# Two-layer conditioned transformer trunk with gated linear and two local attentions

A Trainium2 kernel in Tile, and a series of changes to it. Each change is traced through the code, then its result is given.

The kernel runs two layers over 384 tokens: a mixer with gated linear, sliding-window and neighbourhood attention, then an MLP. `run` walks a list of units, loading weights four units ahead, splitting them into high and low parts two units ahead, and accumulating TensorE matmuls in PSUM. After each mixer unit `step` advances the first entries of `tasks`, which are generators for normalisation and attention, and `after` and `drain` make some of them wait for others. The framework derives every semaphore from the order in which the code issues its accesses, and each tag of a pool shares a fixed number of slots, such as three for `pbx`, four for `t2` and six for `t3`.

## The inputs

The reference program's inputs, by name, type and shape:

~~~text
x_prompt: float32 [1, 128, 1024]
x_sample: float32 [1, 256, 1024]
state_gla: float32 [1, 2, 2, 4, 64, 128]
cache_swa_k: float32 [1, 2, 128, 2, 64]
cache_swa_v: float32 [1, 2, 128, 2, 64]
cache_na_k: float32 [1, 2, 128, 8, 64]
cache_na_v: float32 [1, 2, 128, 8, 64]
c: float32 [1, 1024]
c_ctx: float32 [1024]
w_mod: float32 [2, 1024, 6144]
b_mod: float32 [2, 6144]
norm1: float32 [2, 1024]
norm2: float32 [2, 1024]
w_in: float32 [2, 1024, 6944]
w_a2_f: float32 [2, 16, 256]
b_a_f: float32 [2, 256]
w_a2_b: float32 [2, 16, 256]
b_a_b: float32 [2, 256]
gla_onorm: float32 [2, 128]
qn_swa: float32 [2, 64]
kn_swa: float32 [2, 64]
sink_swa: float32 [2, 8]
qn_na: float32 [2, 64]
kn_na: float32 [2, 64]
rpb_na: float32 [2, 8, 15, 31]
w_pa: float32 [2, 512, 1024]
w_pb: float32 [2, 512, 1024]
w_pc: float32 [2, 512, 1024]
w_o: float32 [2, 1024, 1024]
w_fc1: float32 [2, 1024, 4096]
w_fc2: float32 [2, 4096, 1024]
~~~

## The kernel

This version passes the check below. Parts that the changes do not touch are left out, as marked.

~~~python
from contextlib import ExitStack
import numpy as np
import concourse.bass as bass
import concourse.tile as tile
from concourse import mybir
from concourse._compat import with_exitstack
F32 = mybir.dt.float32
F32R = mybir.dt.float32r
U8 = mybir.dt.uint8
I32 = mybir.dt.int32
AF = mybir.ActivationFunctionType
ALU = mybir.AluOpType
AX = mybir.AxisListType
D = 1024
KT = 8
T = 384
DEPTH = 2
HID = 4096
EPS = 1e-6
BIG = 1.0e30
LEVELS = (64, 32, 16, 8, 4, 2, 1)
OFF = dict(aq=0, ak=256, av=512, ar=1024, al=1536, bq=1568, bk=2080, bv=2208, cq=2336, ck=2848, cv=3360)
GOFF = dict(a=3872, b=4896, c=5920)
CONDS = ((0, slice(0, 128)), (1, slice(128, 384)))
_PAR = [("c", 16)]
# ... lines 26 to 28 left out
PAR = {}
# ... lines 30 to 33 left out
NPAR = _o
@with_exitstack
def trunk_kernel(ctx: ExitStack, tc: tile.TileContext, A: dict):
    nc = tc.nc
    PSUM = bass.MemoryType.PSUM
    pers = ctx.enter_context(tc.tile_pool(name="pers", bufs=1))
    wpool = ctx.enter_context(tc.tile_pool(name="wpool", bufs=3))
    small = ctx.enter_context(tc.tile_pool(name="small", bufs=4))
    npool = ctx.enter_context(tc.tile_pool(name="npool", bufs=1))
    pmm = ctx.enter_context(tc.tile_pool(name="pmm", bufs=4, space=PSUM))
    pbx = ctx.enter_context(tc.tile_pool(name="pbx", bufs=3, space=PSUM))
    pmd = ctx.enter_context(tc.tile_pool(name="pmd", bufs=1, space=PSUM))
    dram = ctx.enter_context(tc.tile_pool(name="dram", bufs=1, space=bass.MemoryType.DRAM))
    def act(out, in_, func=AF.Copy, **kw):
        nc.scalar.activation(out=out, in_=in_, func=func, **kw)
    def tt(out, a, b, op):
        nc.vector.tensor_tensor(out=out, in0=a, in1=b, op=op)
    def stt(out, a, s, b, op0, op1):
        nc.vector.scalar_tensor_tensor(out=out, in0=a, scalar=s, in1=b, op0=op0, op1=op1)
    def ts(out, a, s1, op0, s2=None, op1=None):
        if op1 is None:
            nc.vector.tensor_scalar(out, a, s1, None, op0=op0)
        else:
            nc.vector.tensor_scalar(out, a, s1, s2, op0=op0, op1=op1)
    def mm(out, lhsT, rhs, start=True, stop=True):
        nc.tensor.matmul(out, lhsT, rhs, start=start, stop=stop)
    def mid(ap, n):
        p, m = ap.shape
        return ap.rearrange("p (o m) -> p o m", o=1).to_broadcast([p, n, m])
    def last(ap, n):
        p, m = ap.shape
        return ap.rearrange("p (m o) -> p m o", o=1).to_broadcast([p, m, n])
    def load(name, shape, dt=F32):
        t = pers.tile(shape, dt, name=name)
        nc.sync.dma_start(out=t, in_=A[name])
        return t
    par = load("par", [128, NPAR])
    ident = load("ident", [128, 128])
    def P(n):
        return par[:, PAR[n]]
    xt = {}
    def alloc_x(ct):
        return pers.tile([128, T], F32, tag=f"x{ct}", name=f"x{ct}")
    xdram = dram.tile([D, T], F32, name="xdram")
    def load_x(ct, src):
        xt[ct] = alloc_x(ct)
        nc.sync.dma_start(out=xt[ct], in_=src[ct * 128:(ct + 1) * 128, :])
    for ct in range(KT):
        load_x(ct, A["x"])
    ones = pers.tile([128, 256], F32, name="ones")
    nc.vector.memset(ones, 1.0)
    sT = pers.tile([128, KT, 32], F32, name="sT")
    nc.gpsimd.memset(sT, 0.0)
    th = small.tile([128, 16], F32, tag="s16", name="th")
# ... lines 88 to 91 left out
    def late_consts():
        consts["swam"] = load("swam", [128, 2, T])
        for name, shape in (("lvl", [128, len(LEVELS) * 128]), ("colok", [128, 64])):
            r = wpool.tile([128, 1024], F32, tag="raw", name="mraw", bufs=NRAW)[:, :shape[1]]
            nc.sync.dma_start(out=r, in_=A[name])
            consts[name] = pers.tile(shape, U8, name=name)
# ... lines 98 to 101 left out
        for i in range(2):
            t_ = pers.tile([128, 640], F32, name=f"tb{i}")
# ... lines 104 to 106 left out
    def rstd(ss, n, inv):
        xe = small.tile([128, 16], F32, tag="rx", name="rx")[:, :n]
        y = small.tile([128, 16], F32, tag="ry", name="ry")[:, :n]
        t = small.tile([128, 16], F32, tag="rt", name="rt")[:, :n]
# ... lines 111 to 118 left out
    class Unit:
        alloc = None
        pre = None
        def __init__(self, srcs, comp, split=True, needs=()):
            self.srcs, self.comp, self.split, self.needs = srcs, comp, split, needs
        def load(self):
            if self.alloc:
                self.raw = self.alloc()
            else:
                self.raw = wpool.tile([128, 1024], F32, tag="raw", name="raw", bufs=NRAW)
            for dst, src in self.srcs:
                nc.sync.dma_start(out=dst(self.raw), in_=src)
        def cut(self):
            if not self.split:
                return
            self.hi = wpool.tile([128, 1024], F32R, tag="whi", name="whi", bufs=NHI)
            self.lo = wpool.tile([128, 1024], F32R, tag="wlo", name="wlo", bufs=NHI)
            n = self.n
            act(self.hi[:, :n], self.raw[:, :n])
            tt(self.lo[:, :n], self.raw[:, :n], self.hi[:, :n], ALU.subtract)
    units = []
    def add_unit(srcs, comp, n=1024, split=True, needs=()):
        u = Unit(srcs, comp, split, needs)
        u.n = n
        units.append(u)
    modcol = [pers.tile([128, 48, 2], F32, name=f"modcol{l}") for l in range(DEPTH)]
    a1 = [pers.tile([128, KT, 2], F32, name=f"a1_{l}") for l in range(DEPTH)]
    a2 = [pers.tile([128, KT, 2], F32, name=f"a2_{l}") for l in range(DEPTH)]
    g1 = [pers.tile([128, KT, 2], F32, name=f"g1_{l}") for l in range(DEPTH)]
    mdst = {}
    def mod_cols(l, acc, n, pt, dst, bias):
        for i in range(n):
            nc.tensor.transpose(pt[:, i, :], acc[:, i * 128:(i + 1) * 128], ident)
        v = pt.rearrange("p n (j r) -> p n r j", j=4)[:, :, 0:2, :]
        nc.vector.tensor_reduce(out=dst, in_=v, axis=AX.X, op=ALU.add)
        tt(dst, dst, last(bias, 2), ALU.add)
    def mod_units(l, cc, acc_alloc, raw_alloc=None):
        w = A["w_mod"][l].rearrange("(k p) n -> p k n", p=128)
        out = []
        for u in range(4):
            def comp(un, u=u):
                if u == 0:
                    mdst["ps"] = pmd.tile([128, 512], F32, tag="md", name="md")
# ... lines 162 to 166 left out
                if u == 3:
                    acc = acc_alloc()
                    act(acc, ps)
                    pc = pbx.tile([128, 4, 128], F32, tag="bx", name="pc")
# ... lines 171 to 183 left out
    def mod_first(kt, raws, acc_alloc):
        w = A["w_mod"][0].rearrange("(k p) n -> p k n", p=128)
        class U:
            needs, n, pre = (), 0, None
            def load(self):
                self.raw = []
                for s_ in range(2):
                    r = raws(s_)
                    nc.sync.dma_start(out=r, in_=w[:, :, s_ * D + kt * 128:s_ * D + kt * 128 + 128])
                    self.raw.append(r)
            def cut(self):
                pass
            def comp(self, _):
                ps = pmd.tile([128, 4, 128], F32, tag="md", name="md")
# ... lines 198 to 208 left out
    def norm_acc(ct):
        sq = npool.tile([128, T], F32, tag="nsq", name="nsq", bufs=2)
        act(sq, xt[ct], AF.Square)
        if ct == 0:
            nst["acc"] = npool.tile([128, T], F32, tag="nacc", name="nacc", bufs=1)
# ... lines 214 to 219 left out
        ps = pbx.tile([128, 4], F32, tag="bx", name="nss")
        for t in range(3):
            mm(ps[:, t:t + 1], src[:, t * 128:(t + 1) * 128], ones[:, 0:1])
        if ct == KT - 2:
            nst["ss"] = small.tile([128, 4], F32, tag="nss", name="nsum", bufs=1)
# ... lines 225 to 228 left out
    def norm_head():
        n = small.tile([128, 16], F32, tag="nch", name="nch", bufs=1)
# ... lines 231 to 234 left out
        for _ in range(3):
            for c in range(3):
                c1 = slice(c, c + 1)
                stt(t[:, c1], y[:, c1], xh[:, c1], y[:, c1], ALU.mult, ALU.mult)
            stt(y, t, 1.5, y, ALU.add, ALU.mult)
        pr = pbx.tile([128, T], F32, tag="bx", name="nrs")
        for c in range(3):
            mm(pr[:, c * 128:(c + 1) * 128], y[:, c:c + 1].to_broadcast([128, 128]), ident)
        rs = npool.tile([128, T], F32, tag="nacc", name="nrb", bufs=1)
        act(rs, pr)
        nst["pr"], nst["rs"] = pr, rs
        hs["hh"] = pers.tile([128, KT, T], F32R, tag="hh", name="hh")
        hs["hl"] = pers.tile([128, KT, T], F32R, tag="hl", name="hl")
    def norm_kt(kt, sc, sh, halloc):
        hh, hl = hs["hh"][:, kt, :], hs["hl"][:, kt, :]
        u = npool.tile([128, T], F32, tag="nsq", name="nu", bufs=2)
        tt(u, xt[kt], nst["pr"] if kt == 0 else nst["rs"], ALU.mult)
        h = halloc()
        for c, s_ in CONDS:
            act(hh[:, s_], u[:, s_], AF.Identity, scale=sc[:, kt, c:c + 1], bias=sh[:, kt, c:c + 1])
            ts(h[:, s_], u[:, s_], sc[:, kt, c:c + 1], ALU.mult, sh[:, kt, c:c + 1], ALU.add)
        tt(hl, h, hh, ALU.subtract)
    tasks = []
    done = set()
    def spawn(name, gen):
        tasks.append((name, gen))
    def step(width=2):
        for name, gen in tasks[:width]:
            try:
                with tc.high_priority(offset=HP):
                    next(gen)
            except StopIteration:
                tasks.remove((name, gen))
                done.add(name)
    def drain(names):
        n = 0
        while not all(x in done for x in names):
            step()
            n += 1
            assert n < 100000
    def run(us, rate, la_load=4, la_cut=2):
        n = len(us)
        for i in range(-la_load, n):
            if i + la_load < n:
                us[i + la_load].load()
            if 0 <= i + la_cut < n and i + la_cut >= 0:
                us[i + la_cut].cut()
            if i >= 0:
                u = us[i]
                if u.needs:
                    drain(u.needs)
                if u.pre:
                    u.pre()
                u.comp(u)
                for _ in range(rate(i) if callable(rate) else rate):
                    step()
    def feat_units(w, c0, nk, xin, evac, first_needs=(), nc_=2):
        out = []
        stt_ = {}
        kk = 8 // nc_
        nu = nk // kk
        wid = 128 * nc_
        for u in range(nu):
            def comp(un, u=u):
                hh, hl = xin()
                for c in range(nc_):
                    if u == 0:
                        stt_[c] = pmm.tile([128, T], F32, tag="mm", name="mmf")
                    ps = stt_[c]
                    for i in range(kk):
                        kt = kk * u + i
                        a = i * wid + c * 128
                        wh, wl = un.hi[:, a:a + 128], un.lo[:, a:a + 128]
                        mm(ps, wh, hh(kt), kt == 0, False)
                        mm(ps, wh, hl(kt), False, False)
                        mm(ps, wl, hh(kt), False, kt == nk - 1)
                    if u == nu - 1:
                        evac(c, ps)
            src = w[u * kk * 128:(u + 1) * kk * 128, c0:c0 + wid].rearrange("(k p) n -> p k n", p=128)
            un = Unit([(lambda r: r.rearrange("p (k n) -> p k n", k=kk), src)], comp,
                      needs=first_needs if u == 0 else ())
# ... lines 316 to 318 left out
    def tok_units(l, pieces, evac):
# ... lines 320 to 323 left out
        for u in range(4):
            def comp(un, u=u):
                for t in range(3):
                    if u == 0:
                        stt_[t] = pmm.tile([128, 512], F32, tag="mm", name="mmt")
# ... lines 329 to 349 left out
    def h_in():
        hh, hl = hs["hh"], hs["hl"]
        return (lambda k: hh[:, k, :]), (lambda k: hl[:, k, :])
    def x_update(l, ct, ps, gate):
        for c, s in CONDS:
            stt(xt[ct][:, s], ps[:, s], gate[:, ct, c:c + 1], xt[ct][:, s], ALU.mult, ALU.add)
    def mixer(l, mp):
        M = {}
        us = []
        def mt(shape, tag, bufs, name, dt=F32):
            return mp.tile(shape, dt, tag=tag, name=name, bufs=bufs)
        def t2(name, n=512):
            return mt([128, 512], "t2", 4, name)[:, :n]
        def t3(name):
            return mt([128, 770], "t3", 6, name)
        def w25(name):
            return mt([128, 640], "w25", 4, name)
        def bx(shape, name):
            return pbx.tile(shape, F32, tag="bx", name=name)
# ... lines 369 to 382 left out
        def new_oT(m):
            M["oTh" + m] = mt([128, 4, T], "oTh", 2, "oTh", F32R)
            M["oTl" + m] = mt([128, 4, T], "oTl", 2, "oTl", F32R)
        def prep():
            kctx = t2("kctx", 128)
            nc.sync.dma_start(out=kctx, in_=A["cache_swa_k"][0, l].rearrange("t h d -> t (h d)"))
            nc.sync.dma_start(out=M["vB"][:, 3, :], in_=A["cache_swa_v"][0, l].rearrange("t h d -> t (h d)"))
            kc2 = t2("kc2")
            nc.sync.dma_start(out=kc2, in_=A["cache_na_k"][0, l].rearrange("t h d -> t (h d)"))
            nc.sync.dma_start(out=M["vC"][:, 3, :], in_=A["cache_na_v"][0, l].rearrange("t h d -> t (h d)"))
            rope = consts["rope"]
            tq = M["tq"]
            ts(M["gq"], P(f"qs{l}"), 0.125, ALU.mult)
            ts(M["gc"], P(f"qc{l}"), 0.125, ALU.mult)
            ts(M["on"], P(f"on{l}"), 0.5, ALU.mult)
            for i, (g, s) in enumerate(((P(f"qs{l}"), 0.125), (P(f"ks{l}"), 1.0))):
                gv = g.rearrange("p (a h e) -> p a h e", a=2, h=2)
                for t in range(2):
                    stt(tq[:, 2 * i, t, :], rope[:, 0, t, :], s, g, ALU.mult, ALU.mult)
                    sv = rope[:, 1, t, :].rearrange("p (a h e) -> p a h e", a=2, h=2)
                    ov = tq[:, 2 * i + 1, t, :].rearrange("p (a h e) -> p a h e", a=2, h=2)
                    for h in range(2):
                        stt(ov[:, :, h, :], sv[:, :, h, :], s, gv[:, :, 1 - h, :], ALU.mult, ALU.mult)
            yield
            ps = bx([128, 128], "pk")
            nc.tensor.transpose(ps, kctx, ident)
            act(M["kTB"][:, 384:512], ps)
            ps = bx([128, 4, 128], "pk")
            for j in range(4):
                nc.tensor.transpose(ps[:, j, :], kc2[:, j * 128:(j + 1) * 128], ident)
            act(M["kTC"][:, :, 128:256], ps)
            nc.vector.tensor_copy(M["kTC"][:, :, 512:640], M["kTC"][:, :, 128:256])
            yield
        def b_norm(t):
            a = qk[t]
            sq = t3("sq")[:, :640]
            act(sq, a, AF.Square)
            ss = small.tile([128, 16], F32, tag="ss", name="ss")
            nc.vector.tensor_reduce(out=ss[:, 0:10], in_=sq.rearrange("p (h d) -> p h d", d=64), axis=AX.X, op=ALU.add)
            yield
            y = rstd(ss[:, 0:10], 10, 1.0 / 64)
            a3 = a.rearrange("p (h d) -> p h d", d=64)
            tt(a3, a3, last(y, 64), ALU.mult)
            yield
            if t == 0:
                o = t3("bo")[:, :640]
                tt(o[:, :512].rearrange("p (j t d) -> p t j d", j=4, t=2), a[:, :512].rearrange("p (t j d) -> p t j d", t=2, j=4),
                   M["gq"].rearrange("p (o q d) -> p o q d", o=1, q=1).to_broadcast([128, 2, 4, 64]), ALU.mult)
                tt(o[:, 512:].rearrange("p (h d) -> p h d", d=64), a3[:, 8:10, :], mid(P(f"ks{l}"), 2), ALU.mult)
                nc.gpsimd.dma_start(out=A["o_swa_k"][l], in_=o[:, 512:])
                a = o
            else:
                o1, o2 = t3("o1")[:, :640], t3("o2")[:, :640]
                for i, (c0, nh) in enumerate(((0, 8), (512, 2))):
                    av = a[:, c0:c0 + nh * 64]
                    tC, tS = M["tq"][:, 2 * i, t - 1, :], M["tq"][:, 2 * i + 1, t - 1, :]
                    tt(o1[:, c0:c0 + nh * 64].rearrange("p (h d) -> p h d", d=64), av.rearrange("p (h d) -> p h d", d=64),
                       mid(tC, nh), ALU.mult)
                    a5 = av.rearrange("p (n a h e) -> p n a h e", a=2, h=2, e=16)
                    o5 = o2[:, c0:c0 + nh * 64].rearrange("p (n a h e) -> p n a h e", a=2, h=2, e=16)
                    s4 = tS.rearrange("p (o a h e) -> p o a h e", o=1, a=2, h=2)
                    for h in range(2):
                        tt(o5[:, :, :, h, :], a5[:, :, :, 1 - h, :], s4[:, :, :, h, :].to_broadcast([128, nh, 2, 16]), ALU.mult)
                v = "p (t j d) -> p t j d"
                tt(a[:, :512].rearrange("p (j t d) -> p t j d", j=4, t=2), o1[:, :512].rearrange(v, t=2, j=4),
                   o2[:, :512].rearrange(v, t=2, j=4), ALU.add)
                tt(a[:, 512:], o1[:, 512:], o2[:, 512:], ALU.add)
            yield
            ps = bx([128, 4, 128], "pq")
            for j in range(4):
                nc.tensor.transpose(ps[:, j, :], a[:, j * 128:(j + 1) * 128], ident)
            act(M["qTB"][:, :, t * 128:(t + 1) * 128], ps)
            ps = bx([128, 128], "pk")
            nc.tensor.transpose(ps, a[:, 512:], ident)
            act(M["kTB"][:, t * 128:(t + 1) * 128], ps)
            yield
        def c_norm(t, z, isk):
            ss = small.tile([128, 16], F32, tag="ss", name="ss")
            sq = t2("csq")
            act(sq, z, AF.Square)
            nc.vector.tensor_reduce(out=ss[:, 0:8], in_=sq.rearrange("p (h d) -> p h d", d=64), axis=AX.X, op=ALU.add)
            yield
            y = rstd(ss[:, 0:8], 8, 1.0 / 64)
            z3 = z.rearrange("p (h d) -> p h d", d=64)
            tt(z3, z3, last(y, 64), ALU.mult)
            yield
            if isk and t == 0:
                kn = t2("kn")
                tt(kn.rearrange("p (h d) -> p h d", d=64), z3, mid(P(f"kr{l}"), 8), ALU.mult)
                nc.gpsimd.dma_start(out=A["o_na_k"][l], in_=kn)
            c0 = (0, 256, 384)[t]
            dst, g = (M["kTC"][:, :, c0:c0 + 128], P(f"kc{l}")) if isk else (M["qTC"][:, :, t * 128:(t + 1) * 128], M["gc"])
            ps = bx([128, 4, 128], "pq")
            for j in range(4):
                nc.tensor.transpose(ps[:, j, :], z[:, j * 128:(j + 1) * 128], ident)
            act(dst, ps, AF.Identity, scale=g)
            yield
        def attn_prompt(m):
            qT = M["qT" + m]
            for half in range(2):
                r = slice(64 * half, 64 * half + 64)
                ps = bx([128, 4, 128], "sp")
                for j in range(4):
                    kk = M["kTB"][r, 0:128] if m == "B" else M["kTC"][r, j, 0:128]
                    mm(ps[:, j, :], qT[r, j, 0:128], kk)
                mx = small.tile([128, 8], F32, tag="mx", name="mx")
                nc.vector.tensor_reduce(out=mx[:, 0:4], in_=ps, axis=AX.X, op=ALU.max)
                if m == "B":
                    sk = P(f"sink{l}")[:, 4 * half:4 * half + 4]
                    tt(mx[:, 0:4], mx[:, 0:4], sk, ALU.max)
                ts(mx[:, 4:8], mx[:, 0:4], -1.0, ALU.mult)
                pr = t2("pr")
                pr3 = pr.rearrange("p (j k) -> p j k", j=4)
                dn = small.tile([128, 8], F32, tag="dn", name="dn")
                for j in range(4):
                    act(pr3[:, j, :], ps[:, j, :], AF.Exp, bias=mx[:, 4 + j:5 + j], accum_out=dn[:, j:j + 1])
                if m == "B":
                    tt(dn[:, 4:8], sk, mx[:, 0:4], ALU.subtract)
                    act(dn[:, 4:8], dn[:, 4:8], AF.Exp)
                    tt(dn[:, 0:4], dn[:, 0:4], dn[:, 4:8], ALU.add)
                yield
                nc.vector.reciprocal(dn[:, 0:4], dn[:, 0:4])
                tt(pr3, pr3, last(dn[:, 0:4], 128), ALU.mult)
                pp = bx([128, 4, 128], "pp")
                for j in range(4):
                    nc.tensor.transpose(pp[:, j, :], pr3[:, j, :], ident)
                pT = t2("pT").rearrange("p (j k) -> p j k", j=4)
                act(pT, pp)
                yield
                po = bx([128, 4, 128], "po")
                for j in range(4):
                    v = M["vB"][:, 0, r] if m == "B" else M["vC"][:, 0, (2 * j + half) * 64:(2 * j + half) * 64 + 64]
                    mm(po[r, j, :], v, pT[:, j, :])
                act(M["oTh" + m][r, :, 0:128], po[r])
                tt(M["oTl" + m][r, :, 0:128], po[r], M["oTh" + m][r, :, 0:128], ALU.subtract)
                yield
        def attn_pair(m, j):
            qT = M["qT" + m]
            pv = []
            for half in range(2):
                r = slice(64 * half, 64 * half + 64)
                h = j + 4 * half if m == "B" else 2 * j + half
                if m == "C":
                    stg = t2("stg", 384)
                    rp = A["rpb"]
                    for pr in range(2):
                        nc.sync.dma_start(
                            out=stg[64 * pr:64 * pr + 64, :].rearrange("p (j c) -> p j c", j=6),
                            in_=bass.AP(tensor=rp.tensor,
                                        offset=rp.offset + l * 64 * 3720 + h * 465 + (5 - pr) * 31 + 15,
                                        ap=[[3719, 64], [31, 6], [1, 64]]))
                    tb = consts["tb"][h % 2]
                    nc.vector.copy_predicated(out=tb[:, 128:512].rearrange("p (j c) -> p j c", j=6),
                                              mask=mid(consts["colok"], 6),
                                              data=stg.rearrange("p (j c) -> p j c", j=6))
                sc = t3("sc").rearrange("p (t k) -> p t k", t=2)
                mx = small.tile([128, 4], F32, tag="mx2", name="mx2")
                dn = small.tile([128, 2], F32, tag="dn2", name="dn2")
                for t in range(2):
                    ps = bx([128, T], "ps")
                    q = qT[r, j, 128 + 128 * t:256 + 128 * t]
                    if m == "B":
                        mm(ps, q, M["kTB"][r, 128:512])
                        nc.vector.tensor_tensor_reduce(
                            out=sc[:, t, 0:T], in0=ps, in1=consts["swam"][:, t, :], scale=1.0,
                            scalar=P(f"sink{l}")[:, h:h + 1], op0=ALU.add, op1=ALU.max, accum_out=mx[:, t:t + 1])
                    else:
                        o = 256 - 128 * t
                        mm(ps, q, M["kTC"][r, j, o:o + T])
                        o = 256 - 256 * t
                        nc.vector.tensor_tensor_reduce(
                            out=sc[:, t, 0:T], in0=ps, in1=tb[:, o:o + T], scale=1.0,
                            scalar=-3.0e38, op0=ALU.add, op1=ALU.max, accum_out=mx[:, t:t + 1])
                yield
                n = T
                if m == "B":
                    n = T + 1
                    nc.vector.tensor_copy(sc[:, :, T:T + 1], P(f"sink{l}")[:, h:h + 1].to_broadcast([128, 2]).rearrange("p (t o) -> p t o", o=1))
                ts(mx[:, 2:4], mx[:, 0:2], -1.0, ALU.mult)
                for t in range(2):
                    act(sc[:, t, 0:n], sc[:, t, 0:n], AF.Exp, bias=mx[:, 2 + t:3 + t], accum_out=dn[:, t:t + 1])
                nc.vector.reciprocal(dn, dn)
                for t in range(2):
                    ts(sc[:, t, 0:T], sc[:, t, 0:T], dn[:, t:t + 1], ALU.mult)
                yield
                pT = t3("pT")[:, :768].rearrange("p (c q) -> p c q", c=3)
                for t in range(2):
                    pp = bx([128, 3, 128], "pp")
                    for c in range(3):
                        s = c if (m == "B" or t == 0) else (c + 2) % 3
                        nc.tensor.transpose(pp[:, s, :], sc[:, t, c * 128:(c + 1) * 128], ident)
                    act(pT[:, :, t * 128:(t + 1) * 128], pp)
                pv.append((r, 64 * half if m == "B" else 64 * h, pT))
                yield
            po = bx([128, 256], "po")
            for c in range(3):
                for r, o, pT in pv:
# ... lines 580 to 583 left out
        def gla_pre():
            ps = bx([32, T], "pal")
            for t in range(3):
                nc.tensor.transpose(ps[:, t * 128:(t + 1) * 128], M["al"][:, t, :], ident)
# ... lines 588 to 592 left out
            FP = mt([128, 2, 2, T], "qTB", 1, "FP")
# ... lines 594 to 610 left out
            for d in range(2):
                tt(e[d], FP[:, d], e[d], ALU.subtract)
                for p in range(2):
                    L = e[d][:, p, :]
                    F = FP[:, d, p, :]
                    for c0, n in ((0, 128), (128, 256)):
                        if d == 0:
                            nc.vector.tensor_tensor_scan(F[:, c0:c0 + n], ones[:, 0:n], L[:, c0:c0 + n], 0.0, op0=ALU.mult, op1=ALU.add)
                        else:
                            nc.vector.memset(F[:, c0:c0 + 1], 0.0)
                            nc.vector.tensor_tensor_scan(F[:, c0 + 1:c0 + n], ones[:, 0:n - 1], L[:, c0:c0 + n - 1], 0.0, op0=ALU.mult, op1=ALU.add)
                    if d == 1:
                        tt(tot[:, p:p + 1], F[:, T - 1:T], L[:, T - 1:T], ALU.add)
                yield
            M["FP"], M["tot"] = FP, tot
        def gla_main():
            qa, ka = M["aqk"][:, 0:2, :], M["aqk"][:, 2:4, :]
            FP = M["FP"]
            S0 = mt([128, 2, 4, 128], "vC", 1, "S0")
            nc.vector.memset(S0, 0.0)
            for d in range(2):
                for hp in range(2):
                    nc.sync.dma_start(
                        out=S0[64 * hp:64 * hp + 64, d].rearrange("d (g h) v -> h d g v", h=2)[hp],
                        in_=A["state_gla"][0, l, d].rearrange("(g h) d v -> h d g v", h=2)[hp])
            As5 = mt([128, 5, 2, 2, 128], "kTC", 1, "As")
            As = [As5[:, i] for i in range(3)]
            def products(Q, K, t, put, c0=0, s=None):
                s = t if s is None else s
                for hp in range(2):
                    ps = bx([128, 2, 128], "pA")
                    r = slice(64 * hp, 64 * hp + 64)
                    for g in range(2):
                        mm(ps[:, g, :], K[r, g, s * 128 - c0:s * 128 - c0 + 128], Q[r, g, t * 128 - c0:t * 128 - c0 + 128])
                    put(hp, ps)
            for t in range(3):
                products(qa, ka, t, lambda hp, ps: act(As[t][:, hp], ps, AF.Copy, scale=2.0))
                yield
            def decay(b):
                E = []
                nb = 768 // (2 * b)
                for d in range(2):
                    v = FP[:, d, :, :].rearrange("p a (n w) -> p (a n) w", w=2 * b)
                    ref = v[:, :, b - 1 + d:b + d].to_broadcast([128, nb, 2 * b])
                    dv = t3("dd")[:, :768].rearrange("p (n w) -> p n w", w=2 * b)
                    tt(dv, v, ref, ALU.subtract)
                    act(dv[:, :, 0:b], dv[:, :, 0:b], AF.Exp, scale=-1.0 / 16)
                    act(dv[:, :, b:], dv[:, :, b:], AF.Exp, scale=1.0 / 16)
                    E.append(dv)
                return E
            E = decay(LEVELS[0])
            yield
            for li, b in enumerate(LEVELS):
                Q, K = t3("Q")[:, :768], t3("K")[:, :768]
                Qv, Kv = (z.rearrange("p (n w) -> p n w", w=2 * b) for z in (Q, K))
                qv, kv = (z.rearrange("p a (n w) -> p (a n) w", w=2 * b) for z in (qa, ka))
                h1, h2 = slice(0, b), slice(b, 2 * b)
                tt(Qv[:, :, h2], qv[:, :, h2], E[0][:, :, h2], ALU.mult)
                tt(Qv[:, :, h1], qv[:, :, h1], E[1][:, :, h1], ALU.mult)
# ... lines 670 to 672 left out
                if li + 1 < len(LEVELS):
                    E = decay(LEVELS[li + 1])
# ... lines 675 to 679 left out
            E = []
# ... lines 681 to 688 left out
            Q, K = (t3("Q")[:, :512].rearrange("p (a t) -> p a t", a=2) for _ in range(2))
# ... lines 690 to 701 left out
            QS = []
            for d in range(2):
# ... lines 704 to 706 left out
                else:
                    tb_ = small.tile([128, 2], F32, tag="tots", name="tots")
# ... lines 709 to 714 left out
            KS = t3("ks")[:, :512].rearrange("p (d a t) -> p d a t", d=2, a=2)
            fb = small.tile([128, 2], F32, tag="tots", name="fb")
# ... lines 717 to 742 left out
            for t in range(3):
                po = bx([128, 4, 128], "poA")
                for h in range(4):
                    hv = slice(h * 128, (h + 1) * 128)
                    mm(po[:, h, :], As[t][:, h % 2, h // 2, :], M["vA"][:, t, hv], True, t == 0)
                    if t:
                        c = slice((t - 1) * 128, t * 128)
                        mm(po[:, h, :], Ax[t][:, h % 2, h // 2, :], M["vA"][:, 3 - t, hv], False, False)
                        mm(po[:, h, :], QS[0][:, h // 2, c], S0[:, 0, h, :], False, False)
                        mm(po[:, h, :], QS[1][:, h // 2, c], S0[:, 1, h, :], False, True)
                sq = t2("osq")
                sq3 = sq.rearrange("p (h v) -> p h v", h=4)
                act(sq3, po, AF.Square)
                ss = small.tile([128, 16], F32, tag="ss", name="ss")
                nc.vector.tensor_reduce(out=ss[:, 0:4], in_=sq3, axis=AX.X, op=ALU.add)
                y = rstd(ss[:, 0:4], 4, 1.0 / 128)
                o = t2("on")
# ... lines 760 to 762 left out
                yield
                ps = bx([128, 4, 128], "poT")
                for h in range(4):
                    nc.tensor.transpose(ps[:, h, :], o[:, h * 128:(h + 1) * 128], ident)
                c = slice(t * 128, (t + 1) * 128)
                act(M["oThA"][:, :, c], ps, AF.Identity, scale=M["on"])
                stt(M["oTlA"][:, :, c], ps, M["on"], M["oThA"][:, :, c], ALU.mult, ALU.subtract)
                yield
        def after(names, gen):
            while not all(n in done for n in names):
                yield
            yield from gen
        N = lambda s: f"{s}.{l}"
        def ev_c0(t, ps):
            act(M["al"][:, t, :], ps[:, 0:32])
            nc.vector.tensor_copy(qk[t][:, 512:640], ps[:, 32:160])
            nc.vector.tensor_copy(M["vB"][:, t, :], ps[:, 160:288])
            if t == 0:
                nc.gpsimd.dma_start(out=A["o_swa_v"][l], in_=M["vB"][:, 0, :])
                spawn(N("prep"), prep())
            spawn(N(f"bn{t}"), b_norm(t))
            if t == 2:
                new_oT("B")
                spawn(N("aBp"), after([N("bn0"), N("prep")], attn_prompt("B")))
                for j in range(4):
                    spawn(N(f"aB{j}"), after([N(f"bn{i}") for i in range(3)] + [N("prep")], attn_pair("B", j)))
        def ev_cq(t, ps):
            if t == 0:
                drain([N(f"bn{i}") for i in range(3)])
            q = w25("cq")[:, :512]
            act(q, ps)
            spawn(N(f"cq{t}"), c_norm(t, q, False))
        def ev_ck(t, ps):
            if t == 0:
                drain([N(f"cq{i}") for i in range(3)])
            k = w25("ck")[:, :512]
            nc.vector.tensor_copy(k, ps)
            spawn(N(f"ck{t}"), c_norm(t, k, True))
        def ev_cv(t, ps):
            act(M["vC"][:, t, :], ps)
            if t == 0:
                nc.gpsimd.dma_start(out=A["o_na_v"][l], in_=M["vC"][:, 0, :])
            if t == 2:
                new_oT("C")
                spawn(N("aCp"), after([N("ck0")], attn_prompt("C")))
                for j in range(4):
                    spawn(N(f"aC{j}"), after([N(f"ck{i}") for i in range(3)], attn_pair("C", j)))
                spawn(N("gpre"), after([N("aBp")] + [N(f"aB{j}") for j in range(4)], gla_pre()))
        M["sr"] = {}
        def ev_ar(t, ps):
            s = t2("srt")
            act(s, ps, AF.Tanh, scale=0.5)
            M["sr"][t] = w25("sr")[:, :512]
            stt(M["sr"][t], s, 1.0, ps, ALU.add, ALU.mult)
        def ev_aqk(i, ps):
            if i == 0:
                M["aqk"] = mt([128, 4, T], "aqk", 1, "aqk")
            act(M["aqk"][:, i, :], ps, AF.Copy, scale=0.125 if i < 2 else 1.0)
        fps = {}
        for kt in range(KT):
            def comp(un, kt=kt):
                if kt == 0:
                    for c in range(4):
                        fps[c] = pmm.tile([128, T], F32, tag="mm", name="mmf")
                    for t in range(3):
                        fps[4 + t] = bx([128, 512], "mmt")
                hh, hl = hs["hh"][:, kt, :], hs["hl"][:, kt, :]
                for c in range(4):
# ... lines 831 to 856 left out
        def ev_av(t, ps):
            act(M["vA"][:, t, :], ps)
        us += tok_units(l, [(OFF["av"], 512)], ev_av)
        def ev_ar2(t, ps):
            ev_ar(t, ps)
            if t == 2:
                spawn(N("gmain"), after([N("gpre"), N("aCp")] + [N(f"aC{j}") for j in range(4)], gla_main()))
# ... lines 864 to 868 left out
        def o_in(m):
            def f():
                hh, hl = M["oTh" + m.upper()], M["oTl" + m.upper()]
                return (lambda k: hh[:, k, :]), (lambda k: hl[:, k, :])
            return f
        def ev_gate(cp):
            def f(c, ps):
                thr[2 * cp + c] = mt([128, T], "thr", 2, "thr")
                act(thr[2 * cp + c], ps, AF.Tanh, scale=0.5)
            return f
# ... lines 879 to 906 left out
        def m_in():
            def g(i):
                return lambda k: mh["lo" if k < 4 else "hi"][i][:, k % 4, :]
            return g(0), g(1)
        def ev_o(cp):
            def f(c, ps):
                ct = 2 * cp + c
                x_update(l, ct, ps, g1[l])
                norm_acc(ct)
            return f
# ... lines 917 to 919 left out
    def mlp(l, fp):
        h2 = {}
        us = []
        def ev1(hp):
            def f(c, ps):
                if not h2:
                    h2["h"] = fp.tile([128, 32, T], F32R, tag="h2h", name="h2h", bufs=1)
                    h2["l"] = fp.tile([128, 32, T], F32R, tag="h2l", name="h2l", bufs=1)
                i = 2 * hp + c
                r = fp.tile([128, T], F32, tag="rl", name="rl", bufs=2)
                act(r, ps, AF.Relu)
                tt(r, r, r, ALU.mult)
                act(h2["h"][:, i, :], r)
                tt(h2["l"][:, i, :], r, h2["h"][:, i, :], ALU.subtract)
            return f
        def h2_in():
            return (lambda k: h2["h"][:, k, :]), (lambda k: h2["l"][:, k, :])
        def ev2(cp):
            def f(c, ps):
                ct = 2 * cp + c
                x_update(l, ct, ps, modcol[l][:, 40:48, :])
                if l == DEPTH - 1:
                    nc.gpsimd.dma_start(out=A["o_y"][ct * 128:(ct + 1) * 128, :], in_=xt[ct])
                else:
                    nc.gpsimd.dma_start(out=xdram[ct * 128:(ct + 1) * 128, :], in_=xt[ct])
                    norm_acc(ct)
            return f
        us += feat_units(A["w_fc1"][l], 0, KT, h_in, ev1(0), nc_=4)
        for u, un in enumerate(us):
            def pre(u=u):
                if u == 0:
                    norm_head()
                for kt in (2 * u, 2 * u + 1):
                    norm_kt(kt, a2[l], modcol[l][:, 24:32, :],
                            lambda: fp.tile([128, T], F32, tag="rl", name="nh", bufs=2))
# ... lines 955 to 960 left out
    def weave(us, extra, start, every):
        out = []
        extra = list(extra)
        for i, u in enumerate(us):
            out.append(u)
            if i >= start and (i - start) % every == 0 and extra:
                out.append(extra.pop(0))
        return out + extra
    import contextlib
    sched = tc.manual_schedule() if MANUAL else contextlib.nullcontext()
    with sched:
        for ct in range(KT):
            norm_acc(ct)
        for l in range(DEPTH):
            with tc.tile_pool(name=f"mix{l}", bufs=1) as mp:
                us = mixer(l, mp)
                if l == 0:
                    n = [0]
                    def raws(s_):
                        tag, b_, w_ = (("oTh", 2, 1536), ("oTl", 2, 1536), ("kTC", 1, 2560), ("vC", 1, 2048))[(0, 1, 0, 1, 2, 3)[n[0] % 6]]
                        n[0] += 1
                        return mp.tile([128, w_], F32, tag=tag, name="mraw", bufs=b_)[:, :1024].rearrange("p (k n) -> p k n", k=KT)
                    def acc():
                        return mp.tile([128, 512], F32, tag="t2", name="macc", bufs=4)
# ... lines 985 to 990 left out
                    def start():
                        norm_head()
                        pre0()
                        late_consts()
# ... lines 995 to 998 left out
                    us = mix + weave(us, ex, 2, 2)
                else:
                    norm_head()
                run(us, RATE)
            with tc.tile_pool(name=f"mlp{l}", bufs=1) as fp:
                us = mlp(l, fp)
                if l + 1 < DEPTH:
                    ex = []
                    for cc in range(12):
                        ex += mod_units(l + 1, cc, lambda: fp.tile([128, 512], F32, tag="macc", name="macc", bufs=1),
                                        lambda: fp.tile([128, 1024], F32, tag="mraw", name="mraw", bufs=2))
                    us = weave(us, ex, 4, 1)
                run(us, 0)
HP = 3000
MANUAL = False
NRAW = 3
NHI = 3
RATE = 3
def _consts():
    f = np.float32
    i = np.arange(128)
    swam = np.zeros((128, 2, 384), f)
    swam[:, 0, 128:256] = np.where(i[None, :] <= i[:, None], 0, -BIG)
    swam[:, 1, 0:128] = np.where(i[None, :] >= i[:, None], 0, -BIG)
    lvl = np.zeros((128, len(LEVELS), 128), f)
    for k, b in enumerate(LEVELS):
        blk = i // (2 * b)
        half = (i // b) % 2
        lvl[:, k, :] = (blk[:, None] == blk[None, :]) & (half[:, None] != half[None, :])
    cq = i % 64
    cs = np.clip(cq - 8, 0, 48)
    ck = np.arange(64)
    colok = ((ck[None, :] >= cs[:, None]) & (ck[None, :] < cs[:, None] + 16)).astype(f)
    n = np.arange(256)
    inv = (f(10000.0) ** (-np.arange(16, dtype=f) / f(16))).astype(f)
    ar = (n // 64).astype(f)[:, None] * inv[None, :]
    ac = (n % 64).astype(f)[:, None] * inv[None, :]
    cos = np.concatenate([np.cos(ar), np.cos(ar), np.cos(ac), np.cos(ac)], 1)
    sin = np.concatenate([-np.sin(ar), np.sin(ar), -np.sin(ac), np.sin(ac)], 1)
    rope = np.stack([cos, sin]).reshape(2, 2, 128, 64).transpose(2, 0, 1, 3).astype(f)
    return dict(ident=np.eye(128, dtype=f), swam=swam, lvl=lvl.reshape(128, -1), colok=colok, rope=rope)
def _layout(inputs):
    f = np.float32
# ... lines 1042 to 1045 left out
    def col(v):
        return v.reshape(-1, 128).T
    par[:, PAR["c"]] = np.stack([col(g["c_ctx"]), col(g["c"][0])], -1).reshape(128, 16)
    wa2 = np.zeros((DEPTH, 32, 512), f)
    for l in range(DEPTH):
# ... lines 1051 to 1055 left out
        par[:, PAR[f"qc{l}"]] = np.tile(g["qn_na"][l], 2)[:, None]
        par[:, PAR[f"kc{l}"]] = np.tile(g["kn_na"][l], 2)[:, None]
# ... lines 1058 to 1070 left out
_OUTS = dict(o_y=(D, T), o_state=(DEPTH, 2, 4, 64, 128), o_swa_k=(DEPTH, 128, 128), o_swa_v=(DEPTH, 128, 128),
             o_na_k=(DEPTH, 128, 512), o_na_v=(DEPTH, 128, 512))
def _results(r):
    y = r["o_y"].T
    return (np.ascontiguousarray(y[None, :128]), np.ascontiguousarray(y[None, 128:]),
            r["o_state"][None],
            r["o_swa_k"].reshape(1, DEPTH, 128, 2, 64), r["o_swa_v"].reshape(1, DEPTH, 128, 2, 64),
            r["o_na_k"].reshape(1, DEPTH, 128, 8, 64), r["o_na_v"].reshape(1, DEPTH, 128, 8, 64))
def kernel(**inputs):
# ... lines 1080 to 1085 left out
    for k, a in _layout(inputs).items():
        arrays[f"in_{k}_dram"] = a
        aps[k] = nc.dram_tensor(f"in_{k}_dram", a.shape, _mybir.dt.from_np(a.dtype), kind="ExternalInput").ap()
    for k, s in _OUTS.items():
        aps[k] = nc.dram_tensor(f"out_{k}_dram", s, F32, kind="ExternalOutput").ap()
# ... lines 1091 to 1095 left out
~~~

## The check

Each version is built for the chip and then run in the instruction-level simulator with its race detector on. The run must end, and the outputs must be finite and agree with the reference within bounds. A version can fail by a data race (a PSUM bank conflict among them), a semaphore race, a deadlock, NaN or inf, wrong values, a read of memory that it has not written, or a refusal by the build. The simulator fills memory that was never written with NaN and refuses most reads of bytes that still belong to an earlier tile. Tile gives a tile its slot at its first write; tiles of one tag take their slots in the order in which the code first writes them, while other ready work may be reordered; a deadlock over slots is found when the kernel is built.

## Change 1, to the kernel above

~~~diff
--- before.py
+++ after.py
@@ -256,10 +256,18 @@
         tt(hl, h, hh, ALU.subtract)
     tasks = []
     done = set()
-    def spawn(name, gen):
-        tasks.append((name, gen))
-    def step(width=2):
-        for name, gen in tasks[:width]:
+    fronts = set()
+    def spawn(name, gen, front=False):
+        if front:
+            k = 0
+            while k < len(tasks) and tasks[k][0] in fronts:
+                k += 1
+            tasks.insert(k, (name, gen))
+            fronts.add(name)
+        else:
+            tasks.append((name, gen))
+    def step(width=None):
+        for name, gen in tasks[:width or WIDTH]:
             try:
                 with tc.high_priority(offset=HP):
                     next(gen)
@@ -276,9 +284,11 @@
         n = len(us)
         for i in range(-la_load, n):
             if i + la_load < n:
-                us[i + la_load].load()
+                with tc.high_priority(offset=HL):
+                    us[i + la_load].load()
             if 0 <= i + la_cut < n and i + la_cut >= 0:
-                us[i + la_cut].cut()
+                with tc.high_priority(offset=HC):
+                    us[i + la_cut].cut()
             if i >= 0:
                 u = us[i]
                 if u.needs:
@@ -479,12 +489,14 @@
             yield
         def attn_prompt(m):
             qT = M["qT" + m]
-            for half in range(2):
+            pss = [bx([128, 4, 128], "sp") for _ in range(2)]
+            for j in range(4):
+                for half in range(2):
+                    r = slice(64 * half, 64 * half + 64)
+                    kk = M["kTB"][r, 0:128] if m == "B" else M["kTC"][r, j, 0:128]
+                    mm(pss[half][:, j, :], qT[r, j, 0:128], kk)
+            for half, ps in enumerate(pss):
                 r = slice(64 * half, 64 * half + 64)
-                ps = bx([128, 4, 128], "sp")
-                for j in range(4):
-                    kk = M["kTB"][r, 0:128] if m == "B" else M["kTC"][r, j, 0:128]
-                    mm(ps[:, j, :], qT[r, j, 0:128], kk)
                 mx = small.tile([128, 8], F32, tag="mx", name="mx")
                 nc.vector.tensor_reduce(out=mx[:, 0:4], in_=ps, axis=AX.X, op=ALU.max)
                 if m == "B":
@@ -780,7 +792,7 @@
             if t == 0:
                 nc.gpsimd.dma_start(out=A["o_swa_v"][l], in_=M["vB"][:, 0, :])
                 spawn(N("prep"), prep())
-            spawn(N(f"bn{t}"), b_norm(t))
+            spawn(N(f"bn{t}"), b_norm(t), front=FRONT)
             if t == 2:
                 new_oT("B")
                 spawn(N("aBp"), after([N("bn0"), N("prep")], attn_prompt("B")))
@@ -791,13 +803,13 @@
                 drain([N(f"bn{i}") for i in range(3)])
             q = w25("cq")[:, :512]
             act(q, ps)
-            spawn(N(f"cq{t}"), c_norm(t, q, False))
+            spawn(N(f"cq{t}"), c_norm(t, q, False), front=FRONT)
         def ev_ck(t, ps):
             if t == 0:
                 drain([N(f"cq{i}") for i in range(3)])
             k = w25("ck")[:, :512]
             nc.vector.tensor_copy(k, ps)
-            spawn(N(f"ck{t}"), c_norm(t, k, True))
+            spawn(N(f"ck{t}"), c_norm(t, k, True), front=FRONT)
         def ev_cv(t, ps):
             act(M["vC"][:, t, :], ps)
             if t == 0:
@@ -1009,7 +1021,11 @@
                                         lambda: fp.tile([128, 1024], F32, tag="mraw", name="mraw", bufs=2))
                     us = weave(us, ex, 4, 1)
                 run(us, 0)
-HP = 3000
+HP = 0
+FRONT = True
+WIDTH = 2
+HC = 0
+HL = 0
 MANUAL = False
 NRAW = 3
 NHI = 3
~~~

The change adds front-of-queue spawning for `b_norm` and `c_norm`, sets the priority offsets to 0, and issues both halves' score matmuls together in `attn_prompt`. Two things are to be checked: whether the three `pbx` slots suffice while `attn_prompt` keeps its second `sp` tile across yields, and whether `prep` writes `M["gq"]` and `M["tq"]` before any `b_norm` step reads them.

`attn_prompt` first writes both `sp` tiles, two of the three `pbx` slots. `pss[0]` is emptied by `AF.Exp` before the first `yield`. `pss[1]` waits for the second half's `tensor_reduce` and `AF.Exp`, which write only `mx`, `dn` and `pr`. Two slots keep rotating beside it, and `b_norm` and `c_norm` empty their tiles in the step that fills them. This place holds.

`spawn(N("prep"), prep())` appends, while each `b_norm` is inserted behind the names in `fronts`. `tok_units` handles `for t in range(3):` inside one `comp`, and `run` calls `step()` after `u.comp(u)`, so the list begins bn0, bn1, bn2, prep. `b_norm` has four yields, so with `WIDTH = 2` bn0 and bn1 fill both places for five steps, and `prep` first runs in the sixth.

In the third step bn0 multiplies by `M["gq"]`; `ts(M["gq"], P(f"qs{l}"), 0.125, ALU.mult)` is issued three steps later. Dependencies follow issue order, so the read meets unwritten memory. bn1's read of `M["tq"]` is a second fault, issued after it in that step.

Verdict: it reads memory that it has not written, or goes out of bounds.

Result: the version read memory that it had not written, or went out of bounds.

~~~text
RuntimeError: Attempt to read data for sbuf tensor gq_161 (id: 46) accessed memory that's uninitialized
~~~

## Change 2, to the kernel above

~~~diff
--- before.py
+++ after.py
@@ -256,10 +256,18 @@
         tt(hl, h, hh, ALU.subtract)
     tasks = []
     done = set()
-    def spawn(name, gen):
-        tasks.append((name, gen))
-    def step(width=2):
-        for name, gen in tasks[:width]:
+    fronts = set()
+    def spawn(name, gen, front=False):
+        if front:
+            k = 0
+            while k < len(tasks) and tasks[k][0] in fronts:
+                k += 1
+            tasks.insert(k, (name, gen))
+            fronts.add(name)
+        else:
+            tasks.append((name, gen))
+    def step(width=None):
+        for name, gen in tasks[:width or WIDTH]:
             try:
                 with tc.high_priority(offset=HP):
                     next(gen)
@@ -276,9 +284,11 @@
         n = len(us)
         for i in range(-la_load, n):
             if i + la_load < n:
-                us[i + la_load].load()
+                with tc.high_priority(offset=HL):
+                    us[i + la_load].load()
             if 0 <= i + la_cut < n and i + la_cut >= 0:
-                us[i + la_cut].cut()
+                with tc.high_priority(offset=HC):
+                    us[i + la_cut].cut()
             if i >= 0:
                 u = us[i]
                 if u.needs:
@@ -779,8 +789,8 @@
             nc.vector.tensor_copy(M["vB"][:, t, :], ps[:, 160:288])
             if t == 0:
                 nc.gpsimd.dma_start(out=A["o_swa_v"][l], in_=M["vB"][:, 0, :])
-                spawn(N("prep"), prep())
-            spawn(N(f"bn{t}"), b_norm(t))
+                spawn(N("prep"), prep(), front=FRONT)
+            spawn(N(f"bn{t}"), b_norm(t), front=FRONT)
             if t == 2:
                 new_oT("B")
                 spawn(N("aBp"), after([N("bn0"), N("prep")], attn_prompt("B")))
@@ -791,13 +801,13 @@
                 drain([N(f"bn{i}") for i in range(3)])
             q = w25("cq")[:, :512]
             act(q, ps)
-            spawn(N(f"cq{t}"), c_norm(t, q, False))
+            spawn(N(f"cq{t}"), c_norm(t, q, False), front=FRONT)
         def ev_ck(t, ps):
             if t == 0:
                 drain([N(f"cq{i}") for i in range(3)])
             k = w25("ck")[:, :512]
             nc.vector.tensor_copy(k, ps)
-            spawn(N(f"ck{t}"), c_norm(t, k, True))
+            spawn(N(f"ck{t}"), c_norm(t, k, True), front=FRONT)
         def ev_cv(t, ps):
             act(M["vC"][:, t, :], ps)
             if t == 0:
@@ -1009,7 +1019,11 @@
                                         lambda: fp.tile([128, 1024], F32, tag="mraw", name="mraw", bufs=2))
                     us = weave(us, ex, 4, 1)
                 run(us, 0)
-HP = 3000
+HP = 0
+FRONT = True
+WIDTH = 2
+HC = 0
+HL = 0
 MANUAL = False
 NRAW = 3
 NHI = 3
~~~

The change lets `prep`, `b_norm` and `c_norm` be spawned ahead of waiting tasks and sets the priority offsets of task steps, loads and cuts to 0. Two things are to be checked: whether `prep` still writes `M["gq"]` and `M["tq"]` before `b_norm` reads them, and whether `t2` slots held by suspended attention tasks can be released when `c_norm` runs ahead of them.

At `t == 0`, `ev_c0` puts `prep` at the head of `tasks` and bn0 directly behind it, since `spawn` counts past names already in `fronts`. A step therefore advances `prep` before bn0. `M["gq"]` and all of `M["tq"]` are written before `prep`'s first `yield`, so in the first step. bn0 multiplies by `M["gq"]` in its third advance, and bn1 and bn2 start later still. Every read is issued after its write, and the framework orders the pair; an offset of 0 alters priority and not that dependency.

`t2` has four slots. Of the attention tasks, `attn_prompt` carries one tile over a yield: `pr` over the first, `pT` over the second. `attn_pair` consumes `stg` in the step that loads it. `c_norm` writes `csq` and reduces it before its first `yield`, and `kn` is written and sent out in one step.

So a paused prompt pins one slot and each of at most two running `c_norm` tasks needs one at a time, three of four. `pr` is freed by transposes into `pp`, and no `pbx` tile of `c_norm`, `attn_prompt` or `attn_pair` outlives its step. `attn_pair`'s own `pp` empties into a `t3` tile, but with two places at most two pairs are in flight and each holds at most three of the six `t3` slots, so `pp` always finds room.

Verdict: it passes the check.

Result: the version passed the check.

## Change 3, on top of change 2

~~~diff
--- before.py
+++ after.py
@@ -1021,13 +1021,13 @@
                 run(us, 0)
 HP = 0
 FRONT = True
-WIDTH = 2
+WIDTH = 4
 HC = 0
 HL = 0
 MANUAL = False
 NRAW = 3
 NHI = 3
-RATE = 3
+RATE = 2
 def _consts():
     f = np.float32
     i = np.arange(128)
~~~

The change raises `WIDTH` from 2 to 4 and lowers `RATE` from 3 to 2, so each step advances up to four tasks. Two things are to be checked: whether the six `t3` slots suffice for the `sc` and `pT` tiles of all `attn_pair` generators in flight, and whether the three `pbx` slots can always be released as those generators interleave.

`attn_pair` writes `sc`, trades it for `pT` in its third advance, and keeps that `pT` until `po`, after both heads. Layer 1 runs two steps per unit, so the last unit of c0 and the first three of cq's four `tok_units` units give eight steps between `ev_c0` and `ev_cq`. Five finish `prep` and `b_norm` and start `aBp`; three leave `aB0`, `aB1` and `aB2` each holding a first `pT`. Then `cq0` to `cq2` fill three of the four places for four steps: the last place ends `aBp`, then `aB0` writes its second `sc`. In the next step `aB1` and `aB2` write theirs. Six of six `t3` slots are held, and `aB3`'s first `sc` is the seventh.

`aB3`'s two `ps` tiles take two `pbx` slots, emptied only by `tensor_tensor_reduce` into that `sc`. The first `pp` of `aB0`'s second head takes the third; its `act` writes a `pT` queued in `t3` behind `aB3`'s `sc`. The second `pp` finds no slot, yet only its transposes finish reading `aB0`'s `sc`. The other `sc` tiles need later `pp` tiles, and the `pT` tiles need `po`, behind second `pT` tiles. The circle is closed.

Verdict: it deadlocks.

Result: the version deadlocked.

~~~text
DeadlockException: Deadlock detected!
Tile S0_9248 (needed by I-9249, InstMemset from kernel.py::640) is waiting for a slot of tag 'vC' of pool 'mix1' (bufs=1); all of that tag's slots are held by vC_7242.
Tile sc_8273 (needed by I-8307, InstTensorCopy from kernel.py::570) is waiting for a slot of tag 't3' of pool 'mix1' (bufs=6); all of that tag's slots are held by pT_8031, pT_8042, pT_8053, sc_8215, sc_8255, sc_8264.
Tile pp_8288 (needed by I-8289, InstMatmult from kernel.py::583) is waiting for a slot of tag 'bx' of pool 'pbx' (bufs=3); all of that tag's slots are held by pp_8283, ps_8276, ps_8279.
[cut]
~~~

## Change 4, on top of change 2

~~~diff
--- before.py
+++ after.py
@@ -489,12 +489,14 @@
             yield
         def attn_prompt(m):
             qT = M["qT" + m]
-            for half in range(2):
+            pss = [bx([128, 4, 128], "sp") for _ in range(2)]
+            for j in range(4):
+                for half in range(2):
+                    r = slice(64 * half, 64 * half + 64)
+                    kk = M["kTB"][r, 0:128] if m == "B" else M["kTC"][r, j, 0:128]
+                    mm(pss[half][:, j, :], qT[r, j, 0:128], kk)
+            for half, ps in enumerate(pss):
                 r = slice(64 * half, 64 * half + 64)
-                ps = bx([128, 4, 128], "sp")
-                for j in range(4):
-                    kk = M["kTB"][r, 0:128] if m == "B" else M["kTC"][r, j, 0:128]
-                    mm(ps[:, j, :], qT[r, j, 0:128], kk)
                 mx = small.tile([128, 8], F32, tag="mx", name="mx")
                 nc.vector.tensor_reduce(out=mx[:, 0:4], in_=ps, axis=AX.X, op=ALU.max)
                 if m == "B":
@@ -529,10 +531,10 @@
         def attn_pair(m, j):
             qT = M["qT" + m]
             pv = []
-            for half in range(2):
-                r = slice(64 * half, 64 * half + 64)
-                h = j + 4 * half if m == "B" else 2 * j + half
-                if m == "C":
+            heads = [j, j + 4] if m == "B" else [2 * j, 2 * j + 1]
+            rows = [slice(0, 64), slice(64, 128)]
+            if m == "C":
+                for tb, h in zip(consts["tb"], heads):
                     stg = t2("stg", 384)
                     rp = A["rpb"]
                     for pr in range(2):
@@ -541,28 +543,24 @@
                             in_=bass.AP(tensor=rp.tensor,
                                         offset=rp.offset + l * 64 * 3720 + h * 465 + (5 - pr) * 31 + 15,
                                         ap=[[3719, 64], [31, 6], [1, 64]]))
-                    tb = consts["tb"][h % 2]
                     nc.vector.copy_predicated(out=tb[:, 128:512].rearrange("p (j c) -> p j c", j=6),
                                               mask=mid(consts["colok"], 6),
                                               data=stg.rearrange("p (j c) -> p j c", j=6))
-                sc = t3("sc").rearrange("p (t k) -> p t k", t=2)
-                mx = small.tile([128, 4], F32, tag="mx2", name="mx2")
+            scs = [t3("sc").rearrange("p (t k) -> p t k", t=2) for _ in range(2)]
+            mxs = [small.tile([128, 4], F32, tag="mx2", name="mx2") for _ in range(2)]
+            for t in range(2):
+                ps = [bx([128, T], "ps") for _ in range(2)]
+                o = 256 - 128 * t
+                for r, p_ in zip(rows, ps):
+                    mm(p_, qT[r, j, 128 + 128 * t:256 + 128 * t], M["kTB"][r, 128:512] if m == "B" else M["kTC"][r, j, o:o + T])
+                o = 256 - 256 * t
+                for i, h in enumerate(heads):
+                    bias, floor = ((consts["swam"][:, t, :], P(f"sink{l}")[:, h:h + 1]) if m == "B" else
+                                   (consts["tb"][i][:, o:o + T], -3.0e38))
+                    nc.vector.tensor_tensor_reduce(out=scs[i][:, t, 0:T], in0=ps[i], in1=bias, scale=1.0, scalar=floor,
+                                                   op0=ALU.add, op1=ALU.max, accum_out=mxs[i][:, t:t + 1])
+            for half, (r, h, sc, mx) in enumerate(zip(rows, heads, scs, mxs)):
                 dn = small.tile([128, 2], F32, tag="dn2", name="dn2")
-                for t in range(2):
-                    ps = bx([128, T], "ps")
-                    q = qT[r, j, 128 + 128 * t:256 + 128 * t]
-                    if m == "B":
-                        mm(ps, q, M["kTB"][r, 128:512])
-                        nc.vector.tensor_tensor_reduce(
-                            out=sc[:, t, 0:T], in0=ps, in1=consts["swam"][:, t, :], scale=1.0,
-                            scalar=P(f"sink{l}")[:, h:h + 1], op0=ALU.add, op1=ALU.max, accum_out=mx[:, t:t + 1])
-                    else:
-                        o = 256 - 128 * t
-                        mm(ps, q, M["kTC"][r, j, o:o + T])
-                        o = 256 - 256 * t
-                        nc.vector.tensor_tensor_reduce(
-                            out=sc[:, t, 0:T], in0=ps, in1=tb[:, o:o + T], scale=1.0,
-                            scalar=-3.0e38, op0=ALU.add, op1=ALU.max, accum_out=mx[:, t:t + 1])
                 yield
                 n = T
                 if m == "B":
@@ -647,12 +645,13 @@
             As = [As5[:, i] for i in range(3)]
             def products(Q, K, t, put, c0=0, s=None):
                 s = t if s is None else s
+                ps = [bx([128, 2, 128], "pA") for _ in range(2)]
+                for g in range(2):
+                    for hp in range(2):
+                        r = slice(64 * hp, 64 * hp + 64)
+                        mm(ps[hp][:, g, :], K[r, g, s * 128 - c0:s * 128 - c0 + 128], Q[r, g, t * 128 - c0:t * 128 - c0 + 128])
                 for hp in range(2):
-                    ps = bx([128, 2, 128], "pA")
-                    r = slice(64 * hp, 64 * hp + 64)
-                    for g in range(2):
-                        mm(ps[:, g, :], K[r, g, s * 128 - c0:s * 128 - c0 + 128], Q[r, g, t * 128 - c0:t * 128 - c0 + 128])
-                    put(hp, ps)
+                    put(hp, ps[hp])
             for t in range(3):
                 products(qa, ka, t, lambda hp, ps: act(As[t][:, hp], ps, AF.Copy, scale=2.0))
                 yield
~~~

The change issues the two halves' matmuls alternately in `attn_prompt`, `attn_pair` and `products`, allocating both halves' tiles up front. Two things are to be checked: whether the three `pbx` slots suffice while `attn_prompt` keeps `pss[1]` across yields and other tasks take tiles in pairs, and whether the `t3` and `mx2` slots cover two `attn_pair` generators each holding both `scs` and `mxs`.

`pss` takes two of three `pbx` slots, and the first half's `AF.Exp` calls empty `pss[0]` before the first `yield`. `pss[1]` crosses three yields; the second half's `tensor_reduce` and `AF.Exp` release it. The other task needs at most two slots at once: `attn_pair`'s `ps` pair, emptied by `tensor_tensor_reduce` before the next `t`. `aCp` queues behind the `aB` tasks, and `gla_main` with its paired `products` waits for `aCp`. The peak is three. The Trainium skill's PSUM page says a group's first matmul clears status bits in its own bank and no data; each half has its own tile and bank, so alternating costs nothing.

With `WIDTH = 2` at most two attention tasks are started and unfinished, because front tasks only delay them. A pair starts with two `scs`; its third advance adds a `pT` and frees `scs[0]`, its sixth adds another and frees `scs[1]`. It never exceeds three `t3` tiles, so two pairs fit six slots. Two `mxs` each make four, the `bufs=4` of `small`. `b_norm`, which also uses `t3`, ends before any pair starts.

Verdict: it passes the check.

Result: the version passed the check.

## Change 5, on top of change 4

~~~diff
--- before.py
+++ after.py
@@ -1020,13 +1020,13 @@
                 run(us, 0)
 HP = 0
 FRONT = True
-WIDTH = 2
+WIDTH = 4
 HC = 0
 HL = 0
 MANUAL = False
 NRAW = 3
 NHI = 3
-RATE = 3
+RATE = 2
 def _consts():
     f = np.float32
     i = np.arange(128)
~~~

The change raises `WIDTH` from 2 to 4 and lowers `RATE` from 3 to 2, with `attn_pair` already allocating both heads' tiles before its first yield. Two things are to be checked: whether the four `mx2` slots can serve the `mxs` of all pairs in flight, and whether the six `t3` slots can hold their `scs` and `pT` tiles without a circular wait.

Each pair writes two `mxs`; `mxs[0]` is last read in its second advance, `mxs[1]` in its fifth. Three pairs want six `mx2` tiles of four, but the second advances of `aB0` and `aB1` are ready without another `mx2`, `t3` or `pbx` slot and free two. When `aB3` starts, `aB0` is past its fifth advance, so only two are held. This place holds.

Three pairs fill `t3` with six `scs`. In the third advance both `pp` tiles fit in `pbx`, so the transposes free `scs[0]` before `pT` needs its slot: three `pT` and three `scs[1]` remain. That is the state after the eight steps that `RATE = 2` gives between `ev_c0` and `ev_cq`, two after the last unit of c0 and six after cq's first three. `cq0` to `cq2` then hold three of four places for four steps, `aBp` ends, and `aB0` to `aB3` share the next step.

`aB3`'s `scs` find `t3` full. Three of its four `ps` tiles fill `pbx`, emptied only by `tensor_tensor_reduce` into those `scs`. Freeing any `scs[1]` needs `pp` tiles behind the fourth `ps`; freeing a `pT` needs `po`, which needs a second `pT` behind `aB3`'s `scs`. None of these tiles can be released.

Verdict: it deadlocks.

Result: the version deadlocked.

~~~text
DeadlockException: Deadlock detected!
Tile S0_9248 (needed by I-9249, InstMemset from kernel.py::638) is waiting for a slot of tag 'vC' of pool 'mix1' (bufs=1); all of that tag's slots are held by vC_7242.
Tile sc_8273 (needed by I-8315, InstTensorCopy from kernel.py::568) is waiting for a slot of tag 't3' of pool 'mix1' (bufs=6); all of that tag's slots are held by pT_8055, pT_8066, pT_8077, sc_7940, sc_7957, sc_7974.
Tile ps_8284 (needed by I-8286, InstMatmult from kernel.py::59) is waiting for a slot of tag 'bx' of pool 'pbx' (bufs=3); all of that tag's slots are held by ps_8277, ps_8278, ps_8283.
Tile whi_9430 (needed by I-9432, InstActivation from kernel.py::48) is waiting for a slot of tag 'whi' (without tag= or offset=, a tile's tag is its name) of pool 'wpool' (bufs=3); all of that tag's slots are held by whi_9273, whi_9322, whi_9378.
[cut]
~~~
